# A change to a kernel

A Trainium2 kernel in raw Bass. Each change is traced through the code before it is run; then its result is given, and at the end why.

## The inputs

From the reference program:

~~~python
D_MODEL = 1024
BATCH = 1
SEQ = 256
DEPTH = 2
DEC_BATCH = 8
DEC_SEQ = 1
PAST_LEN = 1024
PAGE_SIZE = 128
HEAD_DIM = 64
D_MIX = D_MODEL
A_HEADS = 4
A_WIDTH = A_HEADS * HEAD_DIM
A_BRANCHES = ((128, 1), (512, 4), (2048, 16))
A_WIN = max(w for w, _ in A_BRANCHES)
B_HEADS = 8
B_KV_HEADS = 2
B_GROUP = B_HEADS // B_KV_HEADS
B_WIDTH = B_HEADS * HEAD_DIM
B_KV_WIDTH = B_KV_HEADS * HEAD_DIM
CMP_BLK = 32
SEL_BLK = 64
CMP_PER_SEL = SEL_BLK // CMP_BLK
N_SEL = 16
B_WIN = 512
FORCE_BONUS = 16.0
C_WIDTH = D_MIX - A_WIDTH - B_WIDTH
C_BLOCKS = 4
C_BLK = C_WIDTH // C_BLOCKS
CONV_W = 4
LRU_C = 8.0
D_FF = 2816
ALPHA = (2 * DEPTH) ** 0.25
BETA = (8 * DEPTH) ** -0.25
ROPE_THETA = 10000.0
Q_BLK = 128
EPS = 1e-5
SCALE = HEAD_DIM ** -0.5
IN_SPLITS = (A_WIDTH, A_WIDTH, A_WIDTH, B_WIDTH, B_KV_WIDTH, B_KV_WIDTH, B_KV_WIDTH, B_KV_WIDTH, B_KV_WIDTH, B_KV_WIDTH, 3 * B_HEADS, C_WIDTH, C_WIDTH)
IN_IS_VALUE = (0, 0, 1, 0, 0, 1, 0, 1, 0, 1, 0, 0, 0)
~~~

The reference program's inputs, by name, type and shape:

~~~text
x_prompt: float32 [1, 256, 1024]
x_sample: float32 [8, 1, 1024]
cache_a_kv: float32 [2, 8, 1024, 2, 4, 64]
cache_bc_kv: float32 [2, 80, 128, 2, 2, 64]
cache_bs_kv: float32 [2, 80, 128, 2, 2, 64]
cache_bw_kv: float32 [2, 8, 512, 2, 2, 64]
state_c_h: float32 [2, 8, 256]
state_c_conv: float32 [2, 8, 3, 256]
page_table: int32 [8, 8]
w_in: float32 [2, 1024, 2584]
b_gate: float32 [2, 24]
cmp_wk: float32 [2, 32, 64]
cmp_wv: float32 [2, 32, 64]
out_g_a: float32 [2, 256]
out_g_b: float32 [2, 512]
out_g_c: float32 [2, 256]
conv_w: float32 [2, 4, 256]
conv_b: float32 [2, 256]
lru_wr: float32 [2, 4, 64, 64]
lru_br: float32 [2, 256]
lru_wi: float32 [2, 4, 64, 64]
lru_bi: float32 [2, 256]
lru_lam: float32 [2, 256]
w_out: float32 [2, 1024, 1024]
ln_g: float32 [2, 3, 1024]
ln_b: float32 [2, 3, 1024]
ffn_wg: float32 [2, 2, 1024, 2816]
ffn_wu: float32 [2, 2, 1024, 2816]
ffn_wd: float32 [2, 2, 2816, 1024]
~~~

## The kernel

This version passes the check below. Parts that the changes do not touch are left out, as marked.

~~~python
from contextlib import ExitStack
import concourse.bass as bass
from concourse import mybir
P = 128
D_MODEL = 1024
SEQ = 256
DEPTH = 2
DEC = 8
PAST = 1024
PAGE = 128
PAGES = PAST // PAGE
HD = 64
# ... lines 13 to 21 left out
TOK = SEQ + DEC
KC = D_MODEL // P
FC = D_FF // P
TT = SEQ // P
# ... lines 26 to 33 left out
ROW_COL = {AV0: AV, AV1: AV + P, BCK: BC, BCV: BC + P, BSK: BS, BSV: BS + P, BWK: BW, BWV: BW + P, AK0: AK, AK0 + 1: AK + P}
# ... lines 35 to 47 left out
WIN_USE, WOUT_USE = FFN_USES, FFN_USES + 5
# ... lines 49 to 90 left out
class Tally:
    def __init__(self):
        self.n = {}
    def next(self, sem, by=1):
        self.n[sem] = self.n.get(sem, 0) + by
        return self.n[sem]
    def now(self, sem):
        return self.n.get(sem, 0)
def build(nc, x_prompt, x_sample, cache_a_kv, cache_bc_kv, cache_bs_kv, cache_bw_kv, state_c_h, state_c_conv,
# ... lines 100 to 105 left out
    with ctx:
        def sb(name, shape, dt=F32):
            placed[name] = -(-nc.sbuf_base // 32) * 32
            return ctx.enter_context(nc.sbuf_tensor(name, shape, dt))
# ... lines 110 to 112 left out
        def sem(name):
            return ctx.enter_context(nc.semaphore(name))
# ... lines 115 to 211 left out
        stage = carve(3 * D_MODEL, 0).rearrange("p (t n) -> p t n", t=3)
# ... lines 213 to 218 left out
        x_high = rounded("x_high", "z", 0, [P, KC, TOK])
        raw_low = rounded("raw_low", "x", 0, [P, KC, TOK + 2])
        raw_high = rounded("raw_high", "ring", SLOTS * RING_W, [P, KC, TOK + 2])
        mix_x_low, x_low = raw_low[:, :, 0:TOK], raw_high[:, :, 0:TOK]
# ... lines 223 to 255 left out
        def rows_of(t):
            if t < TT:
                return P, slice(t * P, (t + 1) * P)
            return DEC, slice(SEQ, TOK)
        banks = [ctx.enter_context(nc.psum_tensor(f"bank{i}", [P, 512], F32)) for i in range(8)]
# ... lines 261 to 269 left out
        v_full, v_free = sem("v_full"), sem("v_free")
# ... lines 271 to 275 left out
        var_done, std_done, norm_done, x_ready = sem("var_done"), sem("std_done"), sem("norm_done"), sem("x_ready")
# ... lines 277 to 288 left out
        high_done, low_done, low_x_ready, high_x_ready = (
            sem("high_done"), sem("low_done"), sem("low_x_ready"), sem("high_x_ready"))
# ... lines 291 to 301 left out
        vec, act_own = sem("vector_step"), sem("scalar_step")
        stage_ready, rows_stored, states_stored, y_stored = (
            sem("stage_ready"), sem("rows_stored"), sem("states_stored"), sem("y_stored"))
# ... lines 305 to 361 left out
        def _(sp):
            bc_count = [0]
            sp.dma_start(pt_sb[:, :], page_table.rearrange("b p -> (b p)").unsqueeze(0)).then_inc(page_in, 16)
            sp.dma_start(stage[:, 0:TT, :], x_prompt[0].rearrange("(t p) d -> p t d", p=P)).then_inc(x_in, 16)
            sp.dma_start(stage[0:DEC, TT, :], x_sample.rearrange("b s d -> (b s) d")).then_inc(x_in, 16)
            sp.dma_start(consts[:, 0:2 * P], table[:, 0:2 * P]).then_inc(consts_in, 16)
            sp.wait_ge(page_in, 16)
            def load_slot(l, k, parts):
                if l * LAYER_USES + k >= SLOTS:
                    sp.wait_ge(*used(l, k - SLOTS))
                for dst, src in parts:
                    sp.dma_start(dst, src).then_inc(landed[k % SLOTS], 16)
            def ffn_parts(l, j, k, col):
                dst = slot(k).rearrange("p (w c f) -> p w c f", w=2, c=KC)
                return [(dst[:, i, :, :], w[l, j].rearrange("(c p) f -> p c f", p=P)[:, :, col])
                        for i, w in enumerate((ffn_wg, ffn_wu))]
            held = {}
            def page_of(at):
                if at in held:
                    return held[at]
                return sp.value_load(pt_sb[0:1, at:at + 1], min_val=0, max_val=n_pool - 1)
            def load_cache(l, b, parts=range(4)):
                to, landed_kv = cache_of(b), kv_in[HOME[b]]
                for part in parts:
                    if part < 2:
                        for p in range(part * 4, part * 4 + 4):
                            page = page_of(b * PAGES + p)
                            sp.dma_start(to[:, p * 256:(p + 1) * 256],
                                         cache_bs_kv[l, bass.ds(page, 1)].rearrange("o r a h d -> (o r) (a h d)"))\
                                .then_inc(landed_kv, 16)
                    if part == 2:
                        sp.dma_start(to[:, 2048:3072].rearrange("p (t n) -> p t n", t=4),
                                     cache_bw_kv[l, b].rearrange("(t p) a h d -> p t (a h d)", p=P)).then_inc(landed_kv, 16)
                    if part == 3:
                        rows_a = cache_a_kv[l, b].rearrange("r a h d -> r (a h d)")
                        sp.dma_start(to[:, 3072:3584], rows_a[PAST - P:PAST, :]).then_inc(landed_kv, 16)
                        sp.dma_start(to[0:96, 3584:4096],
                                     rows_a[512:896, :].rearrange("(p s) n -> p s n", s=4)[:, 0, :]).then_inc(landed_kv, 16)
                        sp.dma_start(to[96:P, 3584:4096],
                                     rows_a[0:512, :].rearrange("(p s) n -> p s n", s=16)[:, 0, :]).then_inc(landed_kv, 16)
            def load_bc(l, m):
                n = bc_count[0]
                bc_count[0] += 1
                if n >= 2:
                    sp.wait_ge(bc_used, n - 1)
                for i in range(4):
                    at = (m // PAGES * 4 + i) * PAGES + m % PAGES
                    page = page_of(at)
                    sp.dma_start(bc_pages[:, n % 2, i, :],
                                 cache_bc_kv[l, bass.ds(page, 1)].rearrange("o r a h d -> (o r) (a h d)"))\
                        .then_inc(bc_in[n % 2], 16)
            def ffn(l, j, base):
                for g in range(SLOTS):
                    load_slot(l, base + g, ffn_parts(l, j, base + g, slice(g * GROUP, (g + 1) * GROUP)))
                    if l + j + g == 0:
                        sp.dma_start(consts[:, 2 * P:GROUPED], table[:, 2 * P:GROUPED]).then_inc(table_in, 16)
                        sp.wait_ge(groups_cleared, 1)
                        for b in range(HALF):
                            eight = slice(b * 8, b * 8 + 8)
                            sp.dma_start(consts[b * ROW:b * ROW + 8, GROUPED:SAME], table[eight, GROUPED:SAME]).then_inc(table_in, 16)
                            sp.dma_start(consts[b * ROW:b * ROW + 8, SAME + b * ROW:SAME + b * ROW + 8],
# ... lines 423 to 426 left out
                if j:
                    with sp.Fori(1, LOOPED) as i:
                        for s in range(SLOTS):
                            sp.wait_ge(up_full, (2 * l + j) * FC + 2 * (s - SLOTS + 1) + i * (2 * SLOTS))
                            for dst, src in ffn_parts(l, j, base + s, bass.ds(i * (SLOTS * GROUP) + s * GROUP, GROUP)):
                                sp.dma_start(dst, src).then_inc(landed[(base + s) % SLOTS], 16)
                for g in range(LOOPED * SLOTS if j else SLOTS, FFN_GROUPS):
                    load_slot(l, base + g, ffn_parts(l, j, base + g, slice(g * GROUP, (g + 1) * GROUP)))
# ... lines 435 to 438 left out
                for g in range(KC):
                    k = base + FFN_GROUPS + g
                    dst = slot(k)[:, 0:FC * P].rearrange("p (c d) -> p c d", c=FC)
                    load_slot(l, k, [(dst[:, a:a + FC // 2, :], wd[:, a:a + FC // 2, g * P:(g + 1) * P])
                                     for a in (0, FC // 2)])
                    if not j and g == 0:
                        load_bc(l, 2 * DEC - 2)
                        load_bc(l, 2 * DEC - 1)
            for l in range(DEPTH):
                ffn(l, 0, 0)
                w = w_in[l].rearrange("(c p) n -> p c n", p=P)
                def load_w_in(g, *halves):
                    dst = slot(WIN_USE + g).rearrange("p (c n) -> p c n", c=KC)
                    for half in halves:
                        rows_ = slice(half * 4, half * 4 + 4)
                        parts, at_ = [], 0
                        for a, b in WIN_COLS[g]:
                            parts.append((dst[:, rows_, at_:at_ + b - a], w[:, rows_, a:b]))
# ... lines 457 to 459 left out
                if l:
                    sp.wait_ge(a_full, (l - 1) * A_LAYER + GATES_DONE)
                sp.dma_start(gate_w[:, :, :], w[:, :, N_TOKEN_MAJOR:C_COL]).then_inc(gate_w_in, 16)
# ... lines 463 to 466 left out
                sp.wait_ge(low_done, halves_before(l, HEADS_USE) + 2)
                load_cache(l, 1)
                load_w_in(4, 0, 1)
                sp.wait_ge(*used(l, WIN_USE + 2))
                load_cache(l, 2)
                sp.wait_ge(*used(l, WIN_USE + 3))
                load_cache(l, 3)
                load_cache(l, 4)
                sp.wait_ge(*used(l, WIN_USE + 4))
                load_cache(l, 5)
                sp.wait_ge(ring_used, 2 * l + 1)
                load_cache(l, 6)
                load_cache(l, 7)
                wo = w_out[l]
                for g in range(2):
                    dst = slot(WOUT_USE + g).rearrange("p (c n) -> p c n", c=KC)
                    col = slice(g * 512, (g + 1) * 512)
                    rows_b = wo[256:768, col].rearrange("(k g d) n -> k d g n", k=2, g=4)
                    load_slot(l, WOUT_USE + g, [
                        (dst[:, 0:2, :], wo[0:256, col].rearrange("(c p) n -> p c n", p=P)),
                        (dst[0:HD, 2:6, :], rows_b[0]), (dst[HD:P, 2:6, :], rows_b[1]),
# ... lines 488 to 493 stand in the diff
            pool.memset(lru_w[:, :, :], 0.0).then_inc(cleared, 1)
            pool.memset(warm[:, :], 1.0).then_inc(warm_ready, 1)
            for l in range(DEPTH):
                r0, r1 = rows[:, 2 * l, :], rows[:, 2 * l + 1, :]
                for at_, src in ((0, ln_g[l].rearrange("i (c p) -> (i c) p", p=P)),
                                 (24, ln_b[l].rearrange("i (c p) -> (i c) p", p=P)),
                                 (48, out_g_a[l].rearrange("(c p) -> c p", p=P)),
                                 (54, out_g_c[l].rearrange("(c p) -> c p", p=P)),
                                 (56, conv_w[l].rearrange("j (c p) -> (j c) p", p=P)),
                                 (64, conv_b[l].rearrange("(c p) -> c p", p=P)),
                                 (66, lru_br[l].rearrange("(c p) -> c p", p=P)),
                                 (68, lru_bi[l].rearrange("(c p) -> c p", p=P)),
# ... lines 506 to 521 left out
            def subtract_mean(n):
                pool.wait_ge(mean_done, n + 1)
                for c in pool_chunks(n):
                    nc.gpsimd.tensor_tensor(z[:, c, :], z[:, c, :], mean_sb[:, :], ALU.subtract).then_inc(sub_done, 1)
            for l in range(DEPTH):
# ... lines 527 to 539 left out
                pool.dma_start(conv_sample[l].rearrange("b j n -> (b j) n"), finals_t[12:36, :]).then_inc(states_stored, 16)
                pool.wait_ge(rows_ready, (l + 1) * ROWS)
                for col, width, out_p, out_s in ((AK, 512, a_prompt, a_sample), (BC, 256, bc_prompt, bc_sample),
                                                 (BS, 256, bs_prompt, bs_sample), (BW, 256, bw_prompt, bw_sample)):
                    if len(out_p.shape) == 7:
                        dst = out_p[l, 0].rearrange("g r a h d -> r g (a h d)")
                    else:
                        dst = out_p[l, 0].rearrange("(t r) a h d -> r t (a h d)", r=P)
                    pool.dma_start(dst, tokens[:, :, col:col + width]).then_inc(rows_stored, 16)
                    pool.dma_start(out_s[l, :, 0].rearrange("b a h d -> b (a h d)"),
                                   samples[:, col:col + width]).then_inc(rows_stored, 16)
                pool.wait_ge(proj_full, (l + 1) * CHUNKS)
                nc.gpsimd.tensor_tensor(x[:, :, :], x_high[:, :, :].bitcast(F32), mix_x_low[:, :, :].bitcast(F32), ALU.add)\
# ... lines 553 to 566 stand in the diff
            def bank_v():
                n = made.next("v tiles")
                if n > 2:
                    pe.wait_ge(v_free, n - 2)
                return banks[(n - 1) % 2]
            def bank_a():
                n = made.next(a_full)
                if n > 2:
                    pe.wait_ge(a_free, n - 2)
                return banks[2 + (n - 1) % 2]
            read_by, s_tile = [None] * 4, [0]
            def bank_s(read):
                n = s_tile[0] % 4
                made.next(s_full)
                s_tile[0] += 1
                pe.wait_ge(*read_by[n])
                read_by[n] = read
                return banks[s_bank(n)]
            def bank_c():
                return bank_s((s_free, made.next(s_free)))
            mm = nc.tensor.matmul
            def part(*a, **k):
                return mm(*a, skip_group_check=True, **k)
            pe.wait_ge(consts_in, 16)
            pe.wait_ge(x_in, 32)
            for c in range(KC):
                out = bank_v()
                for t in range(3):
                    r, col = rows_of(t)
                    last = nc.tensor.transpose(out[:, col], stage[0:r, t, c * P:(c + 1) * P], ident[0:r, 0:r])
                last.then_inc(v_full, 1)
            def turn_rows():
                pe.wait_ge(rows_in, 16 * 15 * DEPTH)
                for l in range(DEPTH):
                    out = bank_v()
                    nc.tensor.transpose(out[:, 0:72], rows[0:72, 2 * l, :], ident[0:72, 0:72])
                    nc.tensor.transpose(out[:, 128:192], rows[0:64, 2 * l + 1, :], ident[0:64, 0:64]).then_inc(v_full, 1)
                for name in ("cos", "sin"):
                    out = bank_v()
                    for t in range(3):
                        src = table_of(name)[:, t * HD:(t + 1) * HD]
                        for v in range(2):
                            last = part(out[v * HD:(v + 1) * HD, t * P:(t + 1) * P], src, ident, start=True, stop=True)
                    last.then_inc(v_full, 1)
            def wait_x(l, phase, c=KC - 1):
                pe.wait_ge(x_ready, KC * (3 * l + phase) + c + 1)
            def ffn(l, j, base):
                f = 2 * l + j
                pe.wait_ge(v_free, made.now("v tiles"))
                def opening(g):
# ... lines 617 to 622 left out
                    for c in range(KC):
                        if g:
                            pe.wait_ge(low_x_ready, (n + 1) * KC + c + 1)
                            x_parts, cols = (x_high[:, c, :], x_low[:, c, :]), TOK
# ... lines 627 to 629 left out
                        for q in range(2):
                            for i, full in enumerate((gate_full, up_full)):
                                wh, wl = (w[:, c, q * P:(q + 1) * P] for w in halves[i])
                                last = product(banks[4 * g + 2 * q + i][:, 0:cols], wh, wl, *x_parts, c == 0, c == KC - 1)
# ... lines 634 to 639 left out
                def group(k, done, n0):
                    for q in range(2):
# ... lines 642 to 645 left out
                        for i, full in ((0, gate_full), (1, up_full)):
# ... lines 647 to 649 left out
                            for c in range(KC):
                                if isinstance(n0, int) and n0 + q + i == 0:
                                    pe.wait_ge(low_x_ready, (3 * l + 2 * j) * KC + c + 1)
                                last = product(banks[2 * q + i][:, 0:TOK], wh[:, c, q * P:(q + 1) * P],
                                               wl[:, c, q * P:(q + 1) * P], x_high[:, c, :], x_low[:, c, :],
# ... lines 655 to 687 left out
            def compress(l, m):
                four, page = m // PAGES, m % PAGES
                pe.wait_ge(bc_weighted, l * 2 * DEC + m + 1)
                for i in range(4):
                    last = part(banks[6][i * CMP:(i + 1) * CMP, four * 256:(four + 1) * 256],
# ... lines 693 to 699 left out
            def stats(n, last):
# ... lines 701 to 706 left out
                part(banks[6][:, 0:TOK], mean_w, summed, start=not last, stop=last)
                done = part(banks[7][:, 0:TOK], mean_w, squared, start=not last, stop=last)
                if last:
                    done.then_inc(stat_done, 1)
            def residual(n, y_chunk):
                held = 4 if n % 3 == 1 else 2
                for g in range(KC):
                    if g >= held:
                        pe.wait_ge(z_done, n * KC + g - held + 1)
                    y_chunk(g, banks[y_bank(n, g)][:, 0:TOK]).then_inc(y_full, 1)
# ... lines 717 to 721 left out
            def mix(l):
# ... lines 723 to 728 left out
                for m in range(4):
                    out = bank_v() if m < 2 else bank_a()
                    for c in range(KC):
                        if m == 0:
                            pe.wait_ge(low_x_ready, (3 * l + 1) * KC + c + 1)
                        last = product(out[:, 0:TOK], *parts_of(k, c, slice(m * P, (m + 1) * P)),
                                       x_high[:, c, :], mix_x_low[:, c, :], c == 0, c == KC - 1)
                    last.then_inc(v_full if m < 2 else a_full, 1)
                for n in range(FIRST_PART):
# ... lines 738 to 755 left out
                    if n == 9:
# ... lines 757 to 759 left out
                        nc.tensor.transpose(out[0:36, P:2 * P], finals[:, 1, :], ident).then_inc(v_full, 1)
# ... lines 761 to 888 left out
            def prompt_start(l):
# ... lines 890 to 896 left out
                last.then_inc(v_full, 1)
            def cached_blocks(l):
# ... lines 899 to 901 left out
                last.then_inc(v_full, 1)
# ... lines 903 to 925 left out
            def project_c(l):
                pe.wait_ge(c_scaled, l + 1)
                pe.wait_ge(landed[WOUT_USE % SLOTS], landed_value(l, WOUT_USE))
                pe.wait_ge(a_free, made.now(a_full))
# ... lines 930 to 950 left out
            def swap_halves(l, n):
# ... lines 952 to 956 left out
                mm(banks[6 + nth % 2][:, 0:TOK], half_swap, unturned[:, n % 3, :], start=True, stop=True).then_inc(swap_full, 1)
            def row_tile(l, n):
# ... lines 959 to 965 left out
                for t in range(3):
                    r, col = rows_of(t)
# ... lines 968 to 977 left out
            def gate_rows(l):
                pe.wait_ge(a_free, gates_made[0])
                out = bank_v()
                for t in range(3):
                    r, col = rows_of(t)
                    last = nc.tensor.transpose(out[0:r, t * N_GATES:(t + 1) * N_GATES], gates_t[:, col], ident[0:N_GATES, 0:N_GATES])
                last.then_inc(v_full, 1)
# ... lines 985 to 1071 left out
            def sample_start(l, hf):
# ... lines 1073 to 1086 left out
                last.then_inc(v_full, 1)
            def sample_gates(l, hf):
# ... lines 1089 to 1091 left out
                mm(out[:, 0:N_GATES], of_row[0:DEC, hf * P:(hf + 1) * P], gates[0:DEC, 2, :], start=True, stop=True).then_inc(v_full, 1)
            def sample_blocks(l, hf):
                pe.wait_ge(imp_ready, 2 * l + hf + 1)
                out = bank_v()
                mm(out[:, 0:CMP], same_rows, s_cmp[:, :], start=True, stop=True).then_inc(v_full, 1)
# ... lines 1097 to 1108 left out
            def turn_keys(l, hf, g):
# ... lines 1110 to 1115 left out
                last.then_inc(v_full, 1)
            def turn_a(l, hf):
# ... lines 1118 to 1121 left out
                last.then_inc(v_full, 1)
            def turn_own(l, hf):
# ... lines 1124 to 1128 left out
                last.then_inc(v_full, 1)
# ... lines 1130 to 1146 left out
            def sample_out(l, hf):
# ... lines 1148 to 1151 left out
                last.then_inc(v_full, 1)
# ... lines 1153 to 1157 left out
            for half in range(2):
                wait_x(DEPTH, 0, half * 4 + 3)
                for t in range(3):
                    r, col = rows_of(t)
# ... lines 1162 to 1164 left out
                    last.then_inc(v_full, 1)
        @block.scalar
        def _(act):
            made = Tally()
            go = nc.scalar.activation
# ... lines 1170 to 1174 left out
            def own():
                act.wait_ge(act_own, made.now(act_own))
# ... lines 1177 to 1179 left out
            def split_high(k, value, halves=(0, 1)):
                act.wait_ge(landed[k % SLOTS], value)
                for half in halves:
                    if k == HEADS_USE:
                        go(by_pair(high(k, half), 0), by_head(raw(k, half), 0), ACT.Copy)
                        go(by_pair(high(k, half), 1), by_head(raw(k, half), 1), ACT.Copy).then_inc(high_done, 1)
                        continue
                    go(high(k, half), raw(k, half), ACT.Copy).then_inc(high_done, 1)
            def square_chunks(n, ahead):
                go(warm[:, :], warm[:, :], ACT.Sqrt)
                for g in range(KC):
# ... lines 1191 to 1194 left out
                    go(ln_squares[:, g % 2, :], z[:, g, :], ACT.Square).then_inc(sq_done, 1)
# ... lines 1196 to 1199 left out
            def norm(n):
# ... lines 1201 to 1205 left out
                go(rstd[:, 0, :], rstd[:, 0, :], ACT.Sqrt).then_inc(std_done, 1)
# ... lines 1207 to 1209 left out
                for c in range(KC):
# ... lines 1211 to 1215 left out
                    go(x[:, c, :], z[:, c, :], ACT.Identity, **affine).then_inc(x_ready, 1)
                    if split_x(n):
                        go(x_high[:, c, :], z[:, c, :], ACT.Identity, **affine).then_inc(high_x_ready, 1)
            def ffn(l, j):
# ... lines 1220 to 1223 left out
                def opening():
                    split_high(base + 2, landed_value(l, base + 2), (0,))
                    for q in range(2):
                        act.wait_ge(scaled, 2 * (f - 1) + q + 1)
                        go(silu[:, q, :], silu[:, q, :], ACT.Silu, bias=tails[:, 2 * q, 1:2]).then_inc(silu_done, 1)
                    split_high(base + 2, landed_value(l, base + 2), (1,))
                    for q in range(2):
# ... lines 1231 to 1233 left out
                        go(silu[:, q, :], banks[4 + 2 * q][:, 0:TOK], ACT.Silu).then_inc(silu_done, 1)
                def group(g, i=None):
                    k = base + g + 1
                    for q in range(2):
# ... lines 1238 to 1240 left out
                        go(high(k, q), raw(k, q), ACT.Copy).then_inc(high_done, 1)
# ... lines 1242 to 1245 left out
                        go(silu[:, q, :], banks[2 * q][:, 0:TOK], ACT.Silu).then_inc(silu_done, 1)
# ... lines 1247 to 1255 left out
                if f == 0:
                    act.wait_ge(lam_ready, 1)
                    go(rstd[:, 0, 0:4], rstd[:, 0, 0:4], ACT.Exp).then_inc(lam_exp, 1)
# ... lines 1259 to 1266 left out
            def mix(l):
# ... lines 1268 to 1274 left out
                go(gw_high[:, :, :], gate_w[:, :, :], ACT.Copy).then_inc(gw_high_done, 1)
                for c in range(2):
                    ps = bank_a()
                    go(gelu[:, c, :], ps[:, 0:TOK], ACT.Gelu_apprx_tanh).then_inc(a_free, 1)
                for n in range(FIRST_PART):
# ... lines 1280 to 1284 left out
                    if n == 2:
                        ps = bank_a()
                        go(gates_t, ps[0:N_GATES, 0:TOK], ACT.Sigmoid, bias=gate_bias[:, l:l + 1]).then_inc(a_free, 1)
                    if n in (3, 4):
                        c = n - 3
                        for i, dst in enumerate((lru_r, lru_i)):
                            ps = bank_a()
                            go(dst[:, c, :], ps[:, 0:TOK], ACT.Sigmoid,
                               bias=params[:, l, 66 + 2 * i + c:67 + 2 * i + c]).then_inc(a_free, 1)
                    if n == 4:
                        act.wait_ge(a_free, made.now(a_full))
                        for c in range(2):
                            go(lru_t[:, c, :], lru_r[:, c, :], ACT.Tanh, scale=decay[:, l, c:c + 1]).then_inc(gate_r, 1)
                        for c in range(2):
                            go(rstd[:, c, :], lru_r[:, c, :], ACT.Exp, scale=decay[:, l, c:c + 1]).then_inc(gate_r, 1)
                    if n == 7:
                        act.wait_ge(lru_f, l + 1)
                        for c in range(2):
                            go(lru_t[:, c, :], lru_t[:, c, :], ACT.Sqrt, scale=-1.0).then_inc(lru_s, 1)
                    for b, i in EARLY_KEYS.get(n, ()):
                        key_tile(l, b, i)
                    if n == 10:
                        act.wait_ge(c_ready, l + 1)
                        go(c_squares, mixed[:, 6:8, :], ACT.Square).then_inc(c_squared, 1)
                    if n == 11:
                        act.wait_ge(eps_ready, 1)
                        ps = bank_a()
                        go(rstd[:, 2, :], ps[:, 0:TOK], ACT.Sqrt, bias=eps[:, :], scale=D_MODEL / 256).then_inc(a_free, 1)
                        go(warm[:, :], warm[:, :], ACT.Exp)
# ... lines 1314 to 1375 left out
                go(warm[:, :], warm[:, :], ACT.Sqrt)
# ... lines 1377 to 1400 left out
            def key_tile(l, b, i):
                ps = bank_a()
                src = ps[:, :].rearrange("p (t n) -> p t n", t=4 if i < 3 else 2)
                go(ring_keys(b, i), src, ACT.Copy).then_inc(a_free, 1)
            def evict(l, n):
                act.wait_ge(proj_full, l * CHUNKS + n + 1)
                unturned_free(l, n - 3)
                go(unturned[:, n % 3, :], banks[4 + n % 2][:, 0:TOK], ACT.Copy).then_inc(unturned_ready, 1)
            def square(l, c):
                ends = (value_tiles[l, 4], value_tiles[l, 9]) if c < 2 else (value_tiles[l, c - 2], value_tiles[l, c + 3])
                act.wait_ge(v_free, max(ends))
                go(squares[c], mixed[:, c, 0:SEQ], ACT.Square).then_inc(rms_sq, 1)
            def std(l, g):
                n = max(STAT_ORDER.index(c) for c in ((2, 3, 4, 5) if g else (0, 1)))
                act.wait_ge(rms_stat, l * 7 + n + 1)
                go(out_rstd[:, g, 0:SEQ], banks[s_bank(1 - g)][:, 0:SEQ], ACT.Sqrt, bias=eps[:, :],
                   scale=D_MODEL / (512 if g else 256)).then_inc(rms_std, 1)
            def sample_square(l):
                act.wait_ge(v_free, sample_tiles[l, 1])
                go(sample_squares.rearrange("p (c b) -> p c b", c=6), mixed[:, 0:6, SEQ:TOK], ACT.Square).then_inc(rms_sq, 1)
            def sample_std(l):
                act.wait_ge(rms_stat, (l + 1) * 7)
                for g in range(2):
                    go(out_rstd[:, g, SEQ:TOK], banks[s_bank(1 - g)][:, SEQ:TOK], ACT.Sqrt, bias=eps[:, :],
                       scale=D_MODEL / (512 if g else 256)).then_inc(rms_std, 1)
            def block_exp(l, qb):
                act.wait_ge(pc_masked, 2 * l + qb + 1)
                go(pc[:, :], pc[:, :], ACT.Exp).then_inc(pc_exp, 1)
            def block_turn(l, qb):
# ... lines 1430 to 1432 left out
                go(pc_t[0:HD, :], ps[0:HD, 0:P], ACT.Copy).then_inc(a_free, 1)
            def pair_exp(l, r):
                nk = (PAIR_ORDER[r] // PAIRS + 1) * P
                st = stat[:, r % 4, :]
                for n in range(4):
                    if n % 2 == 0:
                        act.wait_ge(masked, 2 * pairs_done(l, r) - 1 + n // 2)
                    pr = probs[r % 3][:, n * nk:(n + 1) * nk]
                    last = go(pr, pr, ACT.Exp, scale=-1.0, bias=st[:, n:n + 1], accum_out=st[:, 4 + n:5 + n])
                last.then_inc(exps, 1)
            def pair_turn(l, r, h):
                if r >= 2:
                    act.wait_ge(pv_done, pairs_done(l, r - 2))
                ps = bank_a()
                go(probs_t[r % 2][h], ps[:, :], ACT.Copy).then_inc(a_free, 1)
            def sample_exp(l, hf, nth):
# ... lines 1449 to 1454 stand in the diff
                ffn(l, 1)
        @block.vector
        def _(dve):
            made = Tally()
            ttr = nc.vector.tensor_tensor_reduce
            tt, ts, stt, copy = nc.vector.tensor_tensor, nc.vector.tensor_scalar, nc.vector.scalar_tensor_tensor, nc.vector.tensor_copy
            reduce = nc.vector.tensor_reduce
            def bank_v(full=v_full, value=None):
                n = made.next("v tiles")
                dve.wait_ge(full, made.next(v_full) if value is None else value)
                return banks[(n - 1) % 2]
            def free_v(ins):
                ins.then_inc(v_free, 1)
            def v_read():
                dve.wait_ge(v_free, made.now("v tiles"))
            def step(ins):
                ins.then_inc(vec, 1)
                dve.wait_ge(vec, made.next(vec))
            def mark(ins):
                ins.then_inc(vec, 1)
                made.next(vec)
            def settle():
                dve.wait_ge(vec, made.now(vec))
            nc.vector.memset(eps[:, :], EPS).then_inc(eps_ready, 1)
# ... lines 1479 to 1492 stand in the diff
                    value = halves_before(l, k) + half + 1
                    dve.wait_ge(high_done, value if i is None else i * (2 * SLOTS) + value)
                    if k == HEADS_USE:
                        tt(by_pair(low(k, half), 0), by_head(raw(k, half), 0), by_pair(high(k, half), 0).bitcast(F32), ALU.subtract)
                        tt(by_pair(low(k, half), 1), by_head(raw(k, half), 1), by_pair(high(k, half), 1).bitcast(F32), ALU.subtract)\
                            .then_inc(low_done, 1)
                        continue
                    tt(low(k, half), raw(k, half), high(k, half).bitcast(F32), ALU.subtract).then_inc(low_done, 1)
            def columns():
                for l in range(DEPTH):
                    ps = bank_v()
                    copy(params[:, l, :], ps[:, 0:72])
                    free_v(copy(states[:, l, :], ps[:, 128:192]))
                v_read()
                for dst in (cos_f, sin_f):
                    ps = bank_v()
                    free_v(copy(dst[:, :], ps[:, 0:TOK]))
                v_read()
# ... lines 1511 to 1528 left out
            def tail_columns(n):
                g_b = params[:, n // 3, :].rearrange("p (w n) -> p w n", n=24)[:, 0:2, n % 3 * 8:n % 3 * 8 + 8]
                for i, sign in ((0, -1.0), (1, 1.0)):
                    step(ts(raw_high[:, :, TOK + i], g_b[:, i, :], sign, None, ALU.mult))
                    mark(stt(raw_low[:, :, TOK + i], g_b[:, i, :], sign, raw_high[:, :, TOK + i].bitcast(F32),
                             ALU.mult, ALU.subtract))
            def raw_low_of(n, c):
                at_ = n % 3 * 8 + c
                dve.wait_ge(raw_high_done, nth_raw(n) * KC + c + 1)
                stt(raw_low[:, c, 0:TOK], z[:, c, :], params[:, n // 3, at_:at_ + 1], raw_high[:, c, 0:TOK].bitcast(F32),
                    ALU.mult, ALU.subtract).then_inc(raw_low_done, 1)
            def rescaled(dst, ps, tail):
                step(copy(tail, ps[:, TOK:TOK + 2]))
                step(stt(dst, mean_sb[:, :], tail[:, 0:1], ps[:, 0:TOK], ALU.mult, ALU.add))
                return tt(dst, dst, rstd[:, 0, :], ALU.mult)
# ... lines 1544 to 1552 left out
            def residual(n, factor, ahead):
                if raw_first(n):
                    tail_columns(n)
                for g in range(KC):
# ... lines 1557 to 1562 left out
                    stt(z[:, g, :], banks[y_bank(n, g)][:, 0:TOK], factor, x[:, g, :], ALU.mult, ALU.add).then_inc(z_done, 1)
# ... lines 1564 to 1566 left out
                copy(mean_sb[:, :], banks[6][:, 0:TOK]).then_inc(mean_done, 1)
# ... lines 1568 to 1570 left out
                step(tt(v, banks[7][:, 0:TOK], rstd[:, 1, :], ALU.subtract))
# ... lines 1572 to 1576 left out
                for c in range(KC):
                    if c in pool_chunks(n):
                        dve.wait_ge(sub_done, pool_chunks_to(n, c))
                    else:
                        step(tt(z[:, c, :], z[:, c, :], mean_sb[:, :], ALU.subtract))
# ... lines 1582 to 1587 left out
            def low_of_norm(n, c):
                dve.wait_ge(high_x_ready, n * KC + c + 1)
                if n % 3:
                    low_x(c)
                else:
                    tt(mix_x_low[:, c, :], x[:, c, :], x_high[:, c, :].bitcast(F32), ALU.subtract).then_inc(low_x_ready, 1)
            def weight(l, m):
                k = l * 2 * DEC + m
# ... lines 1596 to 1598 left out
            def ffn(l, j):
# ... lines 1600 to 1604 left out
                def group(g, i=None):
                    for q in range(2):
# ... lines 1607 to 1612 left out
                        else:
                            n_th = slice(n, n + 1)
# ... lines 1615 to 1617 left out
                        tt(h, h, banks[2 * q + 1][:, 0:TOK], ALU.mult).then_inc(hidden_done, 1)
# ... lines 1619 to 1621 left out
                        tt(hidden_low[:, n_th, :], both, hidden_high[:, n_th, :].bitcast(F32), ALU.subtract)\
                            .then_inc(hidden_ready, 1)
                        if not j and i is None and 0 <= n - 2 * CMP_GROUP + 1 < 2 * DEC:
                            weight(l, n - 2 * CMP_GROUP + 1)
                def hidden(n, q, value):
# ... lines 1627 to 1630 left out
                    tt(hidden_low[:, n:n + 1, :], both, hidden_high[:, n:n + 1, :].bitcast(F32), ALU.subtract)\
                        .then_inc(hidden_ready, 1)
                def opening():
                    for q in range(2):
                        dve.wait_ge(gate_full, f * FC + q + 1)
                        rescaled(silu[:, q, :], banks[2 * q], tails[:, 2 * q, :]).then_inc(scaled, 1)
                    split_low(l, base + 2, (0,))
                    for q in range(2):
                        value = f * FC + q + 1
                        dve.wait_ge(up_full, value)
                        step(rescaled(ln_squares[:, q, :], banks[2 * q + 1], tails[:, 2 * q + 1, :]))
# ... lines 1642 to 1646 left out
                    for q in range(2):
# ... lines 1648 to 1650 left out
                        tt(silu[:, q, :], silu[:, q, :], banks[5 + 2 * q][:, 0:TOK], ALU.mult).then_inc(hidden_done, 1)
# ... lines 1652 to 1666 left out
                if not j:
                    dve.wait_ge(bc_used, (l + 1) * 2 * DEC)
                    copy(cmp_rows, banks[6][:, :].rearrange("p (h n) -> p h n", h=2)).then_inc(cmp_out, 1)
# ... lines 1670 to 1680 left out
            def rope_sin(l, n):
                nth = l * ROPES + ropes_to(n)
                dve.wait_ge(swap_full, nth)
                sine, dst = sines[:, nth % 2, :], rope_out(n)
                tt(sine, banks[6 + nth % 2][:, 0:TOK], sin_f, ALU.mult).then_inc(swap_free, 1)
                dve.wait_ge(swap_free, nth)
                dve.wait_ge(cos_ready, nth)
                tt(dst, dst, sine, ALU.add).then_inc(rope_ready, 1)
            def row_tile(l, n):
                ps = bank_v(rows_full, row_count(l, n))
                col = slice(ROW_COL[n], ROW_COL[n] + P)
                copy(samples[:, col], ps[0:DEC, 2 * P:3 * P])
                free_v(copy(tokens[:, :, col], ps[:, 0:2 * P].rearrange("p (t n) -> p t n", t=TT)))
                v_read()
                dve.sem_inc(rows_ready, 1)
            def mix(l):
# ... lines 1697 to 1702 left out
                tt(gw_low[:, :, :], gate_w[:, :, :], gw_high[:, :, :].bitcast(F32), ALU.subtract).then_inc(gw_low_done, 1)
# ... lines 1704 to 1708 left out
                dve.sem_inc(swap_made, 1)
                mark(nc.vector.memset(conv_x[:, :, 0:3], 0.0))
                for c in range(2):
                    ps = bank_v()
                    copy(conv_x[:, c, 3:259], ps[:, 0:SEQ])
                    copy(conv_s[:, c, :, 0:3], states[:, l, c * 24:c * 24 + 24].rearrange("p (b j) -> p b j", b=DEC))
                    free_v(copy(conv_s[:, c, :, 3], ps[:, SEQ:TOK]))
                v_read()
                for c in range(2):
                    for j in range(4):
                        wj = par[:, 56 + 2 * j + c:57 + 2 * j + c]
                        for dst, src in ((xc[:, c, 0:SEQ], conv_x[:, c, j:j + SEQ]), (xc[:, c, SEQ:TOK], conv_s[:, c, :, j])):
# ... lines 1721 to 1725 left out
                dve.sem_inc(xc_ready, 1)
                for n in range(FIRST_PART):
# ... lines 1728 to 1734 left out
                    if n == 5:
# ... lines 1736 to 1741 left out
                        dve.sem_inc(lru_f, 1)
                    if n == 6:
                        gate_rows(l)
                    if n == 7:
# ... lines 1746 to 1759 left out
                        dve.sem_inc(finals_ready, 1)
                        tt(mixed[:, 6:8, :], hs, gelu, ALU.mult).then_inc(c_ready, 1)
                        cached_blocks(l)
                    if n == 9:
# ... lines 1764 to 1766 left out
                        dve.sem_inc(state_ready, 1)
# ... lines 1768 to 1854 left out
                dve.sem_inc(mix_ready, 1)
# ... lines 1856 to 1866 left out
            def prompt_products(l):
# ... lines 1868 to 1871 left out
                dve.sem_inc(prod_ready, 1)
            def prompt_start(l):
# ... lines 1874 to 1879 left out
                dve.sem_inc(cmp_ready, 1)
# ... lines 1881 to 1885 left out
            def gate_rows(l):
# ... lines 1887 to 1891 left out
                dve.sem_inc(gates_ready, 1)
            def scale_c(l):
# ... lines 1894 to 1899 left out
                dve.sem_inc(c_scaled, 1)
# ... lines 1901 to 1907 left out
            def scale_samples(l):
# ... lines 1909 to 1915 left out
                dve.sem_inc(yn_ready, 1)
            mx, sm, gt = pc_stat[:, 0:8], pc_stat[:, 8:16], pc_stat[:, 16:24]
            p3 = pc[:, :].rearrange("p (h n) -> p h n", h=8)
            def block_mask(l, qb):
# ... lines 1920 to 1926 left out
                dve.wait_ge(s_free, made.now(s_free))
                step(reduce(mx, p3, AX_X, ALU.max))
                tt(p3, p3, mx.unsqueeze(2).to_broadcast([P, 8, 8]), ALU.subtract).then_inc(pc_masked, 1)
# ... lines 1930 to 1976 left out
            def queries(l, hf):
# ... lines 1978 to 1990 left out
                dve.sem_inc(q_ready, 1)
            def row_selector(l):
                dve.wait_ge(proj_full, (l + 1) * CHUNKS)
                copy(of_row[0:DEC, :].rearrange("p (b r) -> p b r", b=DEC),
                     ident[0:DEC, 0:DEC].unsqueeze(2).to_broadcast([DEC, DEC, ROW])).then_inc(of_row_ready, 1)
# ... lines 1996 to 2002 left out
            def sample_shares(l, hf):
# ... lines 2004 to 2006 left out
                dve.sem_inc(imp_ready, 1)
# ... lines 2008 to 2029 left out
            def mask_window(l, hf):
# ... lines 2031 to 2034 left out
                dve.wait_ge(s_free, made.next(s_free))
                settle()
                tt(st[:, 2:3], st[:, 6:7], st[:, 81:82], ALU.min).then_inc(s_masked, 1)
            def mask_a(l, hf):
# ... lines 2039 to 2042 left out
                dve.wait_ge(s_free, made.next(s_free))
                settle()
                tt(st[:, 3:4], st[:, 7:8], st[:, 82:83], ALU.min).then_inc(s_masked, 1)
            def mask_blocks(l, hf, i):
# ... lines 2047 to 2053 left out
                if i:
                    mark(copy(s_sel[:, 1024:1025], st[:, 80:81]))
                    dve.wait_ge(s_free, made.now(s_free))
                    settle()
                    ts(st[:, 1:2], st[:, 4:5], st[:, 5:6], st[:, 80:81], ALU.min, ALU.min).then_inc(s_masked, 1)
            def norm_window(l, hf):
# ... lines 2060 to 2065 left out
                dve.sem_inc(s_probs, 1)
            def norm_blocks(l, hf):
# ... lines 2068 to 2076 left out
                dve.sem_inc(s_probs, 1)
# ... lines 2078 to 2084 left out
            def turn_own(l, hf):
# ... lines 2086 to 2089 left out
                dve.sem_inc(s_pt, 1)
            def sample_values(l, hf):
# ... lines 2092 to 2096 left out
                dve.sem_inc(outs_ready, 1)
# ... lines 2098 to 2112 left out
            for half in range(2):
                for t in range(3):
# ... lines 2115 to 2118 left out
                    dve.sem_inc(stage_ready, 1)
# ... lines 2120 to 2141 left out
    half = HD // 2
# ... lines 2143 to 2189 left out
~~~

## The check

Each version is built for the chip and then run in the instruction-level simulator with its race detector on. The run must end, and the outputs must be finite and agree with the reference within bounds. A version can fail by a data race, a semaphore race, a deadlock, NaN or inf, wrong values, a read of memory that it has not written, or a refusal by the build. The simulator fills memory that was never written with NaN and refuses most reads of bytes that still belong to an earlier tile.

## Change 1, to the kernel above

~~~diff
--- before.py
+++ after.py
@@ -488,6 +488,12 @@
                         (dst[:, 6:8, :], wo[768:1024, col].rearrange("(c p) n -> p c n", p=P))])
                 sp.wait_ge(mix_ready, l + 1)
                 ffn(l, 1, WOUT_USE + 2)
+            for half in range(2):
+                col = slice(half * 512, (half + 1) * 512)
+                for t in range(3):
+                    sp.wait_ge(stage_ready, 3 * half + t + 1)
+                    dst = y_prompt[0, t * P:(t + 1) * P, col] if t < TT else y_sample[:, 0, col]
+                    sp.dma_start(dst, stage[0:rows_of(t)[0], t, col]).then_inc(y_stored, 16)
         @block.gpsimd
         def _(pool):
             pool.memset(consts[:, GROUPED:SAME + P], 0.0).then_inc(groups_cleared, 1)
@@ -553,14 +559,9 @@
                     .then_inc(x_restored, 1)
                 subtract_mean(3 * l + 1)
                 subtract_mean(3 * l + 2)
-            for half in range(2):
-                col = slice(half * 512, (half + 1) * 512)
-                pool.wait_ge(stage_ready, 3 * (half + 1))
-                pool.dma_start(y_prompt[0].rearrange("(t p) d -> p t d", p=P)[:, :, col], stage[:, 0:TT, col]).then_inc(y_stored, 16)
-                pool.dma_start(y_sample.rearrange("b s d -> (b s) d")[:, col], stage[0:DEC, TT, col]).then_inc(y_stored, 16)
             pool.wait_ge(rows_stored, 16 * 8 * DEPTH)
             pool.wait_ge(states_stored, 16 * 4 * DEPTH)
-            pool.wait_ge(y_stored, 64)
+            pool.wait_ge(y_stored, 16 * 6)
         @block.tensor
         def _(pe):
             made = Tally()
@@ -1449,6 +1450,9 @@
                 k, s_ = ((0, s_cmp), (2, s_win), (3, s_a), (1, s_sel))[nth - 1]
                 act.wait_ge(s_masked, 4 * (2 * l + hf) + nth)
                 go(s_, s_, ACT.Exp, scale=-1.0, bias=s_stat[:, k:k + 1], accum_out=s_stat[:, 8 + k:9 + k]).then_inc(s_exps, 1)
+            for c in range(KC):
+                act.wait_ge(v_full, c + 1)
+                go(x[:, c, :], banks[c % 2][:, 0:TOK], ACT.Copy).then_inc(v_free, 1)
             for l in range(DEPTH):
                 ffn(l, 0)
                 mix(l)
@@ -1479,14 +1483,11 @@
             def low_x(c):
                 tt(x_low[:, c, :], x[:, c, :], x_high[:, c, :].bitcast(F32), ALU.subtract).then_inc(low_x_ready, 1)
             for c in range(KC):
-                ps = bank_v()
-                copy(x[:, c, :], ps[:, 0:TOK])
-                free_v(copy(x_high[:, c, :], ps[:, 0:TOK]))
-                if c:
-                    dve.wait_ge(v_free, c)
-                    low_x(c - 1)
-            v_read()
-            low_x(KC - 1)
+                made.next("v tiles")
+                made.next(v_full)
+                dve.wait_ge(v_free, c + 1)
+                step(copy(x_high[:, c, :], x[:, c, :]))
+                low_x(c)
             dve.sem_inc(x_ready, KC)
             def split_low(l, k, halves=(0, 1), i=None):
                 for half in halves:
~~~

### Trace

1. Hunks in order.
- Hunk 1 (SP): after the `DEPTH` loop, six stores, two halves by three row tiles. Each waits on `stage_ready`, reads `stage`, writes `y_prompt` or `y_sample` and increments `y_stored`.
- Hunk 2 (Pool): its four output stores and two `stage_ready` waits go. The last `y_stored` wait changes from 64 to `16 * 6`.
- Hunk 3 (ACT): before the layer loop, eight Copy activations from `banks[c % 2][:, 0:TOK]` to `x[:, c, :]`. They wait on `v_full` and increment `v_free`.
- Hunk 4 (DVE): the loop stops reading PSUM. It advances its tallies, waits on `v_free`, makes `x_high` from `x` with a `step`, then calls `low_x(c)`.

2. Hunk 1, operand shapes. `stage` is `[P, 3, 1024]` by `rearrange("p (t n) -> p t n", t=3)`.
- half=0, t=0: source `stage[0:128, 0, 0:512]`, destination `y_prompt[0, 0:128, 0:512]`, both [128, 512].
- half=0, t=1: rows 128 to 255, same shape.
- half=0, t=2: `rows_of(2)[0]` is `DEC` = 8, so source `stage[0:8, 2, 0:512]`, destination `y_sample[:, 0, 0:512]`, both [8, 512].
- half=1, t=2: the same with columns 512 to 1023.

The six pieces cover 256 rows and 8 rows over 1024 columns, once each. Partitions come from dim 0 and the last dim is contiguous. Nothing is missed or doubled.

3. Hunk 1, waits. The values are 1, 2, 3, then 4, 5, 6. The DVE producer runs `for half in range(2): for t in range(3):` with `dve.sem_inc(stage_ready, 1)` in the inner body, so increment 3*half+t+1 belongs to exactly the tile that SP stores. Is that increment a completion signal for its own copy? A `sem_inc` is a sequencer instruction, and the PSUM page of the Trainium skill warns that such an increment does not show completion unless something before it waited. The four lines before it (2115 to 2118) are left out. The old Pool wait at 3 needed the third tile's copy complete when its own increment fired, and the same body runs for t=0 and t=1. That is suggestive, but those lines remain unseen. The printed lines show no different order, so no fault can be drawn from them.

4. Hunk 1, overlap of stores and later writes. While the first store reads `stage[:, 0, 0:512]`, DVE goes on to tile t=1 and later to half 1. The loop indices name disjoint (t, column half) blocks. The old code already let the half 0 stores run beside half 1 writes. Finer waits add only overlap between different t, again disjoint bytes. Stage bytes are loaded once at the start by SP under `x_in`, which PE awaits at 32 before any transpose. No conflict follows.

5. Hunks 1 and 2, ending. Six DMAs at 16 each give 96, and Pool waits for `16 * 6` = 96. Intermediate values of a shared DMA semaphore would be ambiguous, as the DMA page warns. Here the sole printed wait is at the full total, so all six must have landed. Does Pool's wait block something SP needs? Pool has finished both layers by then, and SP's stores need only `stage_ready`, which DVE produces after `wait_x(DEPTH, ...)` on PE. SP reaches the stores after `ffn(1, 1, ...)`, whose loads need `used` slots and never a store. No cycle appears. The removed `pool.wait_ge(stage_ready, ...)` guarded only the removed stores. The waits on `rows_stored` and `states_stored` stand.

6. Hunk 3, bank index. PE's `bank_v()` for chunk c has n = c + 1 and returns `banks[(n - 1) % 2]` = `banks[c % 2]`; ACT reads the same. By hand:
- c=0: PE writes bank 0, `v_full` 1. ACT waits 1, reads bank 0, `v_free` 1.
- c=1: bank 1, `v_full` 2, then `v_free` 2.
- c=2: PE waits `v_free` >= n-2 = 1, so bank 0 has been read before it is rewritten.
- c=7: PE waits 6, writes bank 1. ACT waits 8, then `v_free` 8.

PE is at most one tile ahead of the one ACT reads, in the other bank, so PE writes and ACT reads never share a bank. Columns 0:264 are all written: 0:128, 128:256 and 256:264.

7. Hunk 3, operand legality. An fp32 PSUM read with an fp32 SBUF write on ACT is allowed, and `evict` has the same form. Copy is in every table set per the ScalarE page. The result feeds both `x` and `x_high`; a Copy with default scale and bias keeps the value.

8. Two engines now increment `v_free`. Can a wait be met by the wrong one? ACT makes 1 to 8. DVE's first own increment comes from `columns()`, for tile 9, after its loop waited `v_free >= 8` at c=7. So DVE's increments follow all of ACT's. PE's waits at 1 to 6 for tiles 3 to 8, at 7 and 8 for tiles 9 and 10, and `made.now("v tiles")` = 8 at ffn entry are each met only by ACT's ordered increments. The suspicion of a semaphore race ends there.

9. Tallies. DVE calls `made.next("v tiles")` and `made.next(v_full)` eight times, leaving both at 8. The next `bank_v()` gives n=9, waits `v_full` 9 and returns bank 0, as PE's ninth tile does. `v_read()` later waits on totals that include ACT's eight. ACT's literal `c + 1` needs no tally, and ACT's printed later `v_free` waits use absolute tile numbers, still right.

10. Hunk 4, data order. Trip 0: `dve.wait_ge(v_free, 1)` means ACT's write of `x[:, 0, :]` has completed, since the increment sits on that activation. `step(copy(x_high[:, 0, :], x[:, 0, :]))` increments `vec` and waits. Then `low_x(0)` reads `x` and `x_high`, both complete. The Vector page warns that a same-engine read-after-write needs a semaphore; `step` supplies it. Trips 4 and 7 are the same with waits 5 and 8. `step` uses `made.next(vec)`, so later `settle` and `step` values shift consistently.

11. `dve.sem_inc(x_ready, KC)` fires without waiting for `low_x(7)`. What may consumers of `x_ready` read? `x` is complete by the `v_free >= 8` wait and `x_high` by the last `step`. `x_low` readers printed in PE wait on `low_x_ready`, incremented on the subtract itself, eight times as before. Line 617 to 622 of the opening is unseen.

12. Overlays. `x_high` lies in "z" and `raw_low` in "x". ACT now writes "x" before any raw write, since `tail_columns` and `raw_low_of` run on DVE after it saw `v_free` 8. ACT's own later writes to `x` in `norm` follow `var_done`, `norm_done` and similar waits on DVE. `x_low` lies in the ring tail and is written by DVE as before. No new aliasing appears.

13. Deadlock at the start. ACT now waits for `v_full` before `ffn(0, 0)`. PE's transposes need `consts_in`, `x_in` and `v_free`, the last from ACT itself. SP issues both inputs before its first ring wait. DVE waits only on ACT. Pool's `cleared` and `warm_ready` are independent. ACT's unseen lines 1170 to 1174 and 1177 to 1179 precede the loop; nothing printed makes them wait on DVE's result.

14. Weighing. No fault was found. The riskiest new access is the DVE read of `x` written by ACT, closed by `dve.wait_ge(v_free, c + 1)`, with `step` closing the `x_high` read. Next is SP's per-tile read of `stage`, resting on the left-out lines before `dve.sem_inc(stage_ready, 1)`. The forecast is that the version passes.

Verdict before the run: it passes the check (chance of passing: 92 in 100).

### Result

The version passed the check. It also gave the right result on a Trainium2 chip.

## Why change 1 passed

A near version failed with a data race:

~~~text
PsumBankConflict: PSUM bank conflict (core 0): Activation READ(bank0) and the earlier DVE READ(bank0) both use PSUM bank 0, partitions 0-31, and nothing orders them: the earlier instruction is DVE instruction #2 and engine Activation is only synchronized with DVE instructions through #0.
Prior Instruction I-14778 : DVE TensorCopy wait:S[v_full]>=1 out=[dt.float32r@x_high_53_set:[[2112, 128], [1, 264]]] in=[dt.float32@bank0_set:[[512, 128], [1, 264]]]  update:S[vector_step]++1
[cut]
~~~

From that version to this one:

~~~diff
--- before.py
+++ after.py
@@ -593,6 +593,4 @@
             for c in range(KC):
                 out = bank_v()
-                if c >= 2:
-                    pe.wait_ge(x_ready, c - 1)
                 for t in range(3):
                     r, col = rows_of(t)
@@ -1455,5 +1453,5 @@
             for c in range(KC):
                 act.wait_ge(v_full, c + 1)
-                go(x[:, c, :], banks[c % 2][:, 0:TOK], ACT.Copy).then_inc(x_ready, 1)
+                go(x[:, c, :], banks[c % 2][:, 0:TOK], ACT.Copy).then_inc(v_free, 1)
             for l in range(DEPTH):
                 ffn(l, 0)
@@ -1486,9 +1484,10 @@
                 tt(x_low[:, c, :], x[:, c, :], x_high[:, c, :].bitcast(F32), ALU.subtract).then_inc(low_x_ready, 1)
             for c in range(KC):
-                ps = bank_v()
-                step(copy(x_high[:, c, :], ps[:, 0:TOK]))
-                free_v(tt(x_low[:, c, :], ps[:, 0:TOK], x_high[:, c, :].bitcast(F32), ALU.subtract))
-            v_read()
-            dve.sem_inc(low_x_ready, KC)
+                made.next("v tiles")
+                made.next(v_full)
+                dve.wait_ge(v_free, c + 1)
+                step(copy(x_high[:, c, :], x[:, c, :]))
+                low_x(c)
+            dve.sem_inc(x_ready, KC)
             def split_low(l, k, halves=(0, 1), i=None):
                 for half in halves:
~~~

The easiest place to break is PSUM access in the opening loop. The PSUM page states the rule: two different engines must not access one bank and quadrant together, and reads against reads count.

In the near version, ACT ran `go(x[:, c, :], banks[c % 2][:, 0:TOK], ACT.Copy)` after `act.wait_ge(v_full, c + 1)`. DVE took the same tile with `ps = bank_v()` and read it in `copy(x_high[:, c, :], ps[:, 0:TOK])`. One `v_full` value released both engines, and nothing ordered them. The message names exactly this: an Activation read of bank0 against DVE's TensorCopy from bank0 into `x_high`, waiting on `v_full`>=1, with ACT synchronized with DVE only through #0.

Here ACT is the only reader of the bank, and its activation increments `v_free`. DVE runs `dve.wait_ge(v_free, c + 1)` and then reads SBUF: `step(copy(x_high[:, c, :], x[:, c, :]))`. That wait orders ACT's write of `x` before DVE's read, and `step` orders the `x_high` write before `low_x(c)`. The same increment frees the bank for PE: tile n waits for n - 2, so tile 3 waits for `v_free` 1 before rewriting bank 0. DVE's own `v_free` increments begin only after its loop has seen 8, so no PE wait is met by the wrong engine in the printed lines.

The trace in hindsight. The forecast was right. Steps 1, 6 and 10 decided it: the DVE loop stops reading PSUM, so ACT alone reads the bank, and DVE reads `x` only after `v_free` reaches c + 1. Step 6 ruled out PE writes against ACT reads but did not say that a second reader of the bank would itself be a conflict, which is the fault the near version met.

Step 3 rested on the left-out lines before `dve.sem_inc(stage_ready, 1)`; the pass and the chip run show no fault there, without printing the wait. Step 12's claim that `norm` follows `var_done` and `norm_done`, step 8's 8 at ffn entry and step 11's `x_low` readers also lean on left-out lines. The passing check found no race or deadlock in any of them.

To carry over. When a PSUM tile's evacuation moves to another engine, check that no second engine still reads the same bank after the same semaphore value, since two reads collide as well. If the other engine then takes the SBUF copy, check that it waits for an increment that shows the write of that copy complete, as the one attached to the instruction that wrote it does here.
